# A change to a kernel

A Trainium2 kernel in raw Bass. Each change is traced through the code before it is run; then its result is given, and at the end why.

## The inputs

From the reference program:

~~~python
D_MODEL = 1024
BATCH = 1
SEQ = 256
DEPTH = 1
DEC_BATCH = 8
DEC_SEQ = 4
PAST_LEN = 2048
PAGE_SIZE = 128
ML_H = 4
ML_DK = 128
ML_DV = 128
ML_W = ML_H * ML_DV
MLSTM_CHUNK = 64
GD_H = 4
GD_DK = 128
GD_DV = 128
GD_W = GD_H * GD_DV
GD_CONV_CH = 2 * GD_H * GD_DK + GD_W
CONV_W = 4
GDN_CHUNK = 64
XA_H = 4
XA_DH = 128
XA_W = XA_H * XA_DH
MEM_LEN = 256
N_GROUPS = 4
EXPERTS_PER_GROUP = 4
N_EXPERTS = N_GROUPS * EXPERTS_PER_GROUP
TOP_K_IN_GROUP = 2
D_EXPERT = 512
EPS = 1e-6
IN_SIZES = (ML_H * ML_DK, ML_H * ML_DK, ML_W, ML_H, ML_H, ML_W,
            GD_CONV_CH, GD_H, GD_H, GD_W,
            XA_W,
            D_MODEL, D_MODEL, D_MODEL)
N_IN = sum(IN_SIZES)
kernel_name = 'hybrid_mlstm_gdn_memxattn_hmoe_step'
~~~

## The kernel

This version passes the check below. Parts that the changes do not touch are left out, as marked.

~~~python
from contextlib import ExitStack
import numpy as np
import concourse.bass as bass
from concourse import mybir
F32 = mybir.dt.float32
I32 = mybir.dt.int32
ALU = mybir.AluOpType
ACT = mybir.ActivationFunctionType
AX = mybir.AxisListType
D = 1024
KD = D // 128
SEQ, NB, DS = 256, 8, 4
NS = NB * DS
T = SEQ + NS
TILES = [(0, 128), (128, 128), (SEQ, NS)]
# ... lines 16 to 25 left out
G, EG = 4, 4
E = G * EG
SLOTS = 64
EPS = 1e-6
NEG = -1e30
RING, UNIT = 6, 4096
# ... lines 32 to 35 left out
PASSES = -(-T // SLOTS)
# ... lines 37 to 45 left out
C_ID, C_NEGP, C_NEGS, C_LVL = 0, 128, 256, 288
C_SEL = C_LVL + LEVELS * 128
C_BROW = C_SEL + H * 128
C_BCOL = C_BROW + NB * NS
C_IOTA = C_BCOL + NB
C_TRI = C_IOTA + SLOTS
C_FIRST = C_TRI + 128
C_N = C_FIRST + 3 * EG
C_RST = C_N
# ... lines 55 to 61 stand in the diff
    t[:, C_ID:C_ID + 128] = s == l
    t[:, C_NEGP:C_NEGP + 128] = np.where((s // L == l // L) & (s <= l), 0, NEG)
    t[:NS, C_NEGS:C_NEGS + NS] = np.where((s // DS == l // DS) & (s <= l), 0, NEG)[:NS, :NS]
# ... lines 65 to 78 left out
def bc(ap, *shape):
    return ap.to_broadcast(list(shape))
def build(nc, a, out):
    ctx = ExitStack()
    def sb(name, *shape):
        return ctx.enter_context(nc.sbuf_tensor(name, list(shape), F32))
    def sem(name):
        return ctx.enter_context(nc.semaphore(name))
    ring = sb("ring", 128, RING, UNIT)
    cst = sb("cst", 128, C_N)
# ... lines 89 to 94 left out
    PS = ctx.enter_context(nc.psum_tensor("PS", [128, 8, 512], F32))
    ident = cst[:, C_ID:C_ID + 128]
# ... lines 97 to 107 left out
    def place(start, *shape):
        n = int(np.prod(shape[1:]))
        assert start + n <= ARENA, (start, shape)
        v = arena[0:shape[0], start:start + n]
        if len(shape) == 3:
            v = v.rearrange("p (a b) -> p a b", b=shape[2])
        if len(shape) == 4:
            v = v.rearrange("p (a b c) -> p a b c", b=shape[2], c=shape[3])
        return v, start + n
# ... lines 117 to 133 left out
    rst = tiny(128, 3)
    negmax = tiny(128, H)
    psumx = tiny(128, H)
    COL_RS, COL_W, COL_IW, COL_EN, COL_G, COL_B, COL_EG, COL_KD = range(8)
    full = [sem(f"full{b}") for b in range(8)]
    free = [sem(f"free{b}") for b in range(8)]
# ... lines 140 to 150 left out
    def dstep(ins):
        steps["dve"] += 1
        ins.then_inc(dve_step, 1)
        nc.vector.wait_ge(dve_step, steps["dve"])
# ... lines 155 to 158 left out
    S = {}
    def sg(name):
        if name not in S:
            S[name] = sem(name)
        return S[name]
# ... lines 164 to 189 left out
    B0 = p
# ... lines 191 to 195 left out
    M0 = p
# ... lines 197 to 263 left out
    kds = cst[0:NS, C_SEL:C_SEL + W]
    vns = cst[0:NS, C_LVL + 256:C_LVL + 256 + W]
# ... lines 266 to 268 left out
    Ss[3], q = spare(q, 128, NB, DH)
    vnb[1], q = spare(q, NS, NB, DH)
# ... lines 271 to 277 stand in the diff
    assert p <= PAIR_STEP
    x2T = hT[:, :, :]
    hg, p = place(M0, 128, KD, 4 * SLOTS)
    assert PAIR_STEP + UNIT <= M0 and p <= ARENA - 3 * D
# ... lines 282 to 288 stand in the diff
    actb = brT[0][:, :, :].rearrange("p a b -> p (a b)")[:, 512:1024].rearrange("p (a b) -> p a b", a=2)
    actT = [brT[0][:, :, :].rearrange("p a b -> p (a b)")[:, 256 * j:256 * j + 256] for j in range(2)]
    actT += [cst[:, C_LVL + 256 * j:C_LVL + 256 * j + 256] for j in range(2)]
    OUT_ORDER = ((0, 0), (0, 1), (2, 0), (2, 1), (1, 0), (1, 1))
    LAST_ORDER = (2, 0, 1)
# ... lines 294 to 305 stand in the diff
    rtmp = tiny(128, 3, 4)
    rt1 = tiny(128, 12, 3)
    msk = tiny(128, 3, E)
    not_in = tiny(128, 3, EG)[:, :, 0:2 * FIRST_PAIRS]
    first_rank = tiny(128, 3, EG)[:, :, 0:2 * FIRST_PAIRS]
    rkm = tiny(128, 3, E)
    le4 = tiny(128, 3, E)
# ... lines 313 to 339 left out
    for kind, j, n in (("br", 0, 0), ("gate", 0, 0), ("gate", 0, 1), ("gate", 2, 0), ("br", 2, 0), ("gate", 2, 1),
                       ("gate", 1, 0), ("gate", 1, 1), ("br", 1, 0)):
# ... lines 342 to 354 left out
    def unit(name):
        return ring[:, unit_no[name] % RING0, :]
    GROUP = [("xT", j, (5, 6, 7, 5)[j]) for j in range(4)] + [("gu", e, e % 2) for e in range(4)]
    GROUP += [("aT", e, 2) for e in range(4)] + [("dn", j, 3 + j % 2) for j in range(4)]
    g_uses, g_count = {}, [0] * 8
# ... lines 360 to 368 stand in the diff
                   for s_ in range(8)]
    def pair_no(kind, e, g):
        return 6 * g + G_PAIRS.index(("gu", e) if kind in "gu" else ("d", e // 2))
    def gslot(kind, e, g):
        return PAIR_SLOTS[pair_no(kind, e, g) % NPAIR] + ((kind == "u") if kind in "gu" else e % 2)
    def gunits(s_):
        if s_ < RING:
            return ring[:, s_:s_ + 2, :]
        return arena[:, 0:2 * PAIR_STEP].rearrange("p (a b) -> p a b", a=2)[:, :, 0:UNIT]
    def gunit(kind, e, g):
        s_ = gslot(kind, e, g)
        return ring[:, s_, :] if s_ < RING else arena[:, (s_ - RING) * PAIR_STEP:(s_ - RING) * PAIR_STEP + UNIT]
    def pair_rows(rows, pr_, g):
        r = SLOTS * (EG * g + 2 * pr_)
        return rows[r:r + 2 * SLOTS, :]
    def z_written(pr_, p, g):
        return sg(f"z_out{pr_}"), Z_SIGNALS[pr_] * p + 16 * g
    def gready(kind, e, p, g):
        s_ = gslot(kind, e, g)
        before = slot_before[s_] // RING0 + 1
# ... lines 389 to 395 stand in the diff
    def gtaken(kind, j, p, g):
        b, n = g_order(kind, j, p, g)
        return free[b], n
    def moved(kind, j, p, g):
        b, n = g_order(kind, j, p, g)
        return free[b], n + 1
    def gbank(kind, j):
        return PS[:, g_uses[(kind, j)][0], :]
    def gfull(kind, j):
        return full[g_uses[(kind, j)][0]]
    def gfree(kind, j):
        return free[g_uses[(kind, j)][0]]
# ... lines 408 to 413 left out
    def _(pe):
        def use(name, b):
            uses[name] = (b, count[b])
            if count[b]:
                pe.wait_ge(free[b], count[b])
# ... lines 419 to 434 left out
        pe.transpose(o[:, 0:NV], vrow, ident[0:NV, 0:NV]).then_inc(full[6], 1)
        pe.wait_ge(sg("xin4"), 16)
        turn_rows(4, (2, 3))
        def samples(o, src, chunks, w, done):
# ... lines 439 to 442 left out
            ins.then_inc(done, 1)
# ... lines 444 to 456 left out
        pe.wait_ge(*taken(("xT", 4, 1)))
# ... lines 458 to 485 left out
        pe.wait_ge(*taken(("xT", 2, 1)))
# ... lines 487 to 544 left out
        for t, (t0, n) in enumerate(TILES):
# ... lines 546 to 617 left out
        pe.transpose(o[0:NB * H + H, 0:128], nst, ident).then_inc(full[3], 1)
# ... lines 619 to 645 left out
        for t, (t0, n) in enumerate(TILES):
# ... lines 647 to 710 left out
        pe.transpose(o[:, 0:128], hcs, ident).then_inc(full[7], 1)
# ... lines 712 to 763 left out
        for t, (t0, n) in enumerate(TILES):
# ... lines 765 to 894 left out
        def turn_mixed(t, hf):
# ... lines 896 to 898 left out
            if t == 2:
                pe.transpose(o[:, 0:128], mixs[:, hf, :], ident).then_inc(full[hf], 1)
# ... lines 901 to 906 left out
        for nn in range(2):
# ... lines 908 to 934 left out
        def keep_busy(n):
            pe.wait_ge(free[3], count[3])
# ... lines 937 to 959 left out
        pe.wait_ge(sg("msk"), 1)
        pe.wait_ge(sg("ones"), 1)
        o = use("rank", 2)
        for t, (t0, n) in enumerate(TILES):
# ... lines 964 to 967 left out
        for u, (t0, n) in enumerate(TILES):
# ... lines 969 to 973 left out
        def pick_rows(pr_):
            pe.wait_ge(sg("h2p"), 3)
            pe.wait_ge(sg("pick"), pr_ + 1)
            for hf in range(2):
                pe.wait_ge(*gtaken("xT", 2 * pr_ + hf, 0, 0))
# ... lines 979 to 984 left out
                ins.then_inc(gfull("xT", 2 * pr_ + hf), 1)
        def turn_slots(pr_, p, g):
# ... lines 987 to 989 left out
            pe.wait_ge(*((sg(f"xg{pr_}"), 16 * (3 * p + g)) if g else
                         (sg(f"xf{pr_}"), 16 * (p + (pr_ >= FIRST_PAIRS)))))
            for hf in range(2):
                pe.wait_ge(*gtaken("xT", 2 * pr_ + hf, p, g))
                o = gbank("xT", 2 * pr_ + hf)
                for c in range(4):
                    ins = pe.transpose(o[:, 128 * c:128 * c + 128],
                                       xg[pr_][:, 512 * hf + 128 * c:512 * hf + 128 * c + 128], ident)
                ins.then_inc(gfull("xT", 2 * pr_ + hf), 1)
        def group(p, g):
            if g == 0:
                turn_slots(0, p, 0)
            for e in range(EG):
# ... lines 1003 to 1008 stand in the diff
                    turn_act(0, p, g)
                    turn_act(1, p, g)
                if e == 3 and g < G - 1:
                    turn_slots(1, p, g + 1)
# ... lines 1013 to 1019 stand in the diff
            pe.wait_ge(*gtaken("gu", e, p, g))
            o = gbank("gu", e)
            w = gunits(gslot("g", e, g))
            for k in range(KD):
                if e % 2 == 0 and k % 4 == 0:
                    pe.wait_ge(*moved("xT", e + k // 4, p, g))
# ... lines 1026 to 1030 left out
        def turn_act(e, p, g):
            pe.wait_ge(sg("act"), (4 * p + g) * 4 + (e + 1))
            pe.wait_ge(*gtaken("aT", e, p, g))
            o = gbank("aT", e)
# ... lines 1035 to 1044 stand in the diff
                    for x in range(2):
                        pe.wait_ge(*gready("d", 2 * pr_ + x, p, g))
                pe.wait_ge(*gtaken("dn", 2 * pr_ + nn, p, g))
                o = gbank("dn", 2 * pr_ + nn)
                for c in range(4):
                    hf, cc = c // 2, c % 2
                    for x in range(2):
                        w = gunit("d", 2 * pr_ + x, g)[:, D * c + 512 * nn:D * c + 512 * nn + 512]
                        ins = pe.matmul(o[64 * x:64 * x + 64, :],
                                        actT[2 * pr_ + x][:, 128 * cc + 64 * hf:128 * cc + 64 * hf + 64], w,
                                        start=(c == 0), stop=(c == 3))
                ins.then_inc(gfull("dn", 2 * pr_ + nn), 1)
# ... lines 1057 to 1065 left out
    def _(sp):
# ... lines 1067 to 1069 left out
        sp.dma_start(ident, a["table"][:, C_ID:C_ID + 128]).then_inc(sg("id_in"), 16)
        for j in (3, 4):
            sp.dma_start(xin[:, j, :], a["mem_prompt"][0, 128 * (j - 3):128 * (j - 2), :]).then_inc(sg(f"xin{j}"), 16)
        r = 0
        for x, n in ((a["norm_mix"][0], KD), (a["mem_norm"][0], KD), (a["mlstm_norm"][0], H),
                     (a["gdn_norm"][0], 1), (a["norm_ffn"][0], KD)):
            sp.dma_start(vrow[r:r + n, :], x.rearrange("(r c) -> r c", c=128)).then_inc(sg("vrow_in"), 16)
# ... lines 1077 to 1082 left out
        for j, (t0, n) in enumerate(TILES):
            x = a["x_prompt"][0, t0:t0 + n, :] if j < 2 else a["x_sample"].rearrange("b s d -> (b s) d")
            sp.dma_start(xin[0:n, j, :], x).then_inc(sg(f"xin{j}"), 16)
        load_unit(1, *units[1])
        sp.dma_start(cst[:, C_NEGP:C_N], a["table"][:, C_NEGP:C_N]).then_inc(sg("cst_in"), 16)
# ... lines 1088 to 1092 left out
        def last_reader(q, p):
            g, j = divmod(q, 6)
            kind, e = G_PAIRS[j]
            return gfilled("gu", e, p, g) if kind == "gu" else gfilled("dn", 2 * e + 1, p, g)
        def load_pair(q, p):
            first = isinstance(p, int)
            g, j = divmod(q, 6)
            kind, e = G_PAIRS[j]
# ... lines 1101 to 1106 stand in the diff
                sp.wait_ge(sg("Ss_out"), 16 * H)
            elif s_ == 6:
                sp.wait_ge(*filled(("hbT", 2)))
                sp.wait_ge(sg("kv_out"), 32)
            else:
                for x in (s_, s_ + 1):
                    sp.wait_ge(*filled(unit_last[units[slot_before[x]][0]]))
            for kd_, ex in ((("g", e), ("u", e)) if kind == "gu" else (("d", 2 * e), ("d", 2 * e + 1))):
# ... lines 1115 to 1120 left out
                if q == 6 * G - 1:
                    sp.dma_start(dst[:, :, 0:512], src[:, :, 0:512]).then_inc(sg("d_half"), 16)
                else:
                    sp.dma_start(dst, src).then_inc(ring_full[gslot(kd_, ex, g)], 16)
            if q == NPAIR - 1:
                sp.wait_ge(sg("x_out"), 96 * (p + 1))
                for pr_ in range(FIRST_PAIRS if first else 0, 2):
                    sp.dma_start(xg[pr_], pair_rows(xrows, pr_, 0)).then_inc(sg(f"xf{pr_}"), 16)
            if q == 6 * G - 1:
                for ex in (2, 3):
                    src = a["w_exp_down"][0, EG * g + ex].rearrange("(c p) n -> p c n", p=128)
                    dst = gunit("d", ex, g).rearrange("p (c n) -> p c n", c=4)
                    sp.dma_start(dst[:, :, 512:1024], src[:, :, 512:1024]) \
                        .then_inc(ring_full[gslot("d", ex, g)], 16)
# ... lines 1135 to 1144 stand in the diff
            if n >= RING0:
                sp.wait_ge(*filled(unit_last[units[n - RING0][0]]))
            load_unit(n, name, src)
            if unit_no["gout"] <= n < unit_no["gout"] + 2:
                r = 512 * (n - unit_no["gout"])
                sp.dma_start(xrows[r:r + 512, :].rearrange("(p c) n -> p c n", p=128), bc(zrow, 128, 4, D)) \
                    .then_inc(sg("zeroed"), 16)
        load_pairs(0)
        sp.wait_ge(sg("flag"), 1)
# ... lines 1154 to 1166 stand in the diff
        small_in = sg("small_in")
        for dst, src in ((bias4[:, 0:1], a["b_igate"][0]), (bias4[:, 1:2], a["b_fgate"][0]),
                         (bias4[:, 2:3], a["dt_bias"][0]), (bias4[:, 3:4], a["a_log"][0])):
            pool.dma_start(dst, src.rearrange("(n a) -> n a", a=1)).then_inc(small_in, 16)
        pool.dma_start(brb[:, 0:G], a["b_router_group"][0].partition_broadcast(128)).then_inc(small_in, 16)
        pool.dma_start(brb[:, G:20], a["b_router_expert"][0].partition_broadcast(128)).then_inc(small_in, 16)
        pool.dma_start(rset, a["table"][0:H, C_RST:C_RST + T]).then_inc(small_in, 16)
# ... lines 1174 to 1241 left out
        for t, (t0, n) in enumerate(TILES):
            x = a["x_prompt"][0, t0:t0 + n, :] if t < 2 else a["x_sample"].rearrange("b s d -> (b s) d")
            pool.dma_start(x2[0:n, t, :], x).then_inc(sg("x2_in"), 16)
# ... lines 1245 to 1247 left out
        pool.dma_start(gfin, a["final_norm"].partition_broadcast(128)).then_inc(sg("gfin_in"), 16)
        ticks = [0]
        def waited(p):
            if not isinstance(p, int):
                pool.wait_ge(sg("tick"), POOL_TICKS * (p - 1) + (ticks[0] + 1))
                pool.tensor_tensor(tick, ident[0:1, 0:1], ident[0:1, 0:1], ALU.mult).then_inc(sg("tick"), 1)
                ticks[0] += 1
        def scatter_rows():
            for t, (t0, n) in enumerate(TILES):
                for k in range(2):
# ... lines 1258 to 1271 stand in the diff
        def slots_group(p, g):
            if g == 0:
                pool.wait_ge(sg("x_out"), 96 * (p + 1))
                for pr_ in range(2):
                    pool.wait_ge(*gfilled("xT", 2 * pr_ + 1, p, 0))
                    read_slots(pr_, p, 1)
            for pr_ in range(2):
# ... lines 1279 to 1296 stand in the diff
        pool.wait_ge(sg("sid"), 1)
        scatter_rows()
        for g in range(G):
            slots_group(0, g)
        pool.wait_ge(sg("flag"), 1)
# ... lines 1302 to 1315 stand in the diff
    @block.scalar
    def _(act):
        def run(o, i, f, **kw):
            return act.activation(o, i, f, **kw)
        act.preload_act_table_set("natural_log_exp_and_others")
# ... lines 1321 to 1330 left out
        def copy_out(name, o, i, scale=1.0, wait=True):
            if wait:
                act.wait_ge(*filled(name))
            run(o, i, ACT.Copy, scale=scale).then_inc(freed(name), 1)
        def rows_out(name, t, o, scale, f=ACT.Copy, done=None):
# ... lines 1336 to 1338 left out
            else:
                for c in range(4):
                    ins = run(o[0:NS, t, 128 * c:128 * c + 128], bank_of((name, t))[NS * c:NS * c + NS, 0:128], f,
                              scale=scale)
            ins.then_inc(done or freed((name, t)), 1)
        for name, o in (("kvK", memk), ("kvV", memv)):
            for m in range(2):
                act.wait_ge(*filled((name, m)))
                act.mul(o[:, m, :], bank_of((name, m)), rstd[:, 3 + m:4 + m]).then_inc(freed((name, m)), 1)
# ... lines 1348 to 1352 left out
        run(ROW_B, bank_of("gates")[96:100, 0:T], ACT.Exp, scale=-1.0).then_inc(sg("rowB"), 1)
        act.wait_ge(sg("rowZ"), 1)
        astep(run(ROW_E, ROW_E, ACT.Exp))
        run(ROW_E, ROW_E, ACT.Ln, bias=1.0).then_inc(sg("rowL"), 1)
        for t, (t0, n) in enumerate(TILES):
            rows_out("q", t, q_t, 1.0)
        for t, (t0, n) in enumerate(TILES):
            rows_out("k", t, k_t, QSCALE)
        act.wait_ge(sg("rowX"), 1)
        run(STK_EN, ROW_M, ACT.Exp, scale=-1.0)
# ... lines 1363 to 1365 left out
        run(STK_KD, ROW_KD, ACT.Exp).then_inc(sg("rows"), 1)
        act.preload_act_table_set("exp_and_others")
        for t, (t0, n) in enumerate(TILES):
# ... lines 1369 to 1378 left out
        for t, (t0, n) in enumerate(TILES):
# ... lines 1380 to 1388 left out
            for h in range(H):
                ins = run(dx[0:n, h * n:(h + 1) * n], bank_of(("dl", t))[0:n, h * n:(h + 1) * n], ACT.Exp,
                          bias=cols[0:n, t, COL_RS, h:h + 1])
# ... lines 1392 to 1412 left out
            run(hs4[0:n, 4, :], hs4[0:n, 3, :], ACT.Exp, scale=-0.5).then_inc(sg("ms_r"), 1)
        act.wait_ge(*filled(("haT", 2)))
        run(rowG, ROW_G, ACT.Copy).then_inc(sg("rowG"), 1)
        copy_out("nT", nrow, bank_of("nT")[0:NB * H + H, 0:128])
        act.preload_act_table_set("exp_and_others")
        def gate_out(t):
# ... lines 1419 to 1422 left out
            run(gtmp[:, 0:wd], bank_of(("gout", t))[:, 0:wd], ACT.Tanh, scale=0.5).then_inc(sg("gout_e"), 1)
# ... lines 1424 to 1429 left out
        for t, (t0, n) in enumerate(TILES):
# ... lines 1431 to 1436 left out
        for t, (t0, n) in enumerate(TILES):
# ... lines 1438 to 1446 left out
        for i in range(2):
# ... lines 1448 to 1450 left out
            for h in range(H):
                name = ("xs", i, h // 2)
                ins = run(pr[:, h, :], bank_of(name)[:, MEM * (h % 2):MEM * (h % 2) + MEM], ACT.Exp,
                          bias=negmax[:, h:h + 1], accum_out=psumx[:, h:h + 1])
# ... lines 1455 to 1490 left out
        for t, (t0, n) in enumerate(TILES):
# ... lines 1492 to 1499 left out
            run(hs4[0:n, 2:4, :], hs4[0:n, 0:2, :], ACT.Exp, scale=-0.5).then_inc(sg("gss_r"), 1)
# ... lines 1501 to 1506 left out
            for h in range(H):
                ins = run(dG[0:n, h * n:(h + 1) * n], bank_of(("dG", t))[0:n, h * n:(h + 1) * n], ACT.Exp,
                          bias=cols[0:n, t, COL_G, h:h + 1])
# ... lines 1510 to 1537 left out
            run(hs4[0:n, 7, :], hs4[0:n, 6, :], ACT.Exp, scale=-0.5).then_inc(sg("gs_r"), 1)
# ... lines 1539 to 1541 left out
        for nn in range(2):
# ... lines 1543 to 1547 left out
        def rms_x2(t, n, where):
            astep(run(where[0:n, :], x2[0:n, t, :], ACT.Square, accum_out=rst[0:n, t:t + 1]))
            astep(run(rst[0:n, t:t + 1], rst[0:n, t:t + 1], ACT.Ln, scale=1.0 / D, bias=EPS))
            run(rst[0:n, t:t + 1], rst[0:n, t:t + 1], ACT.Exp, scale=-0.5).then_inc(sg("rst"), 1)
        act.preload_act_table_set("natural_log_exp_and_others")
        for i, t in enumerate((0, 2, 1)):
# ... lines 1554 to 1557 left out
            act.wait_ge(sg("rst"), i + 1)
            act.mul(h2p[0:n, t, :].rearrange("p (c f) -> p f c", c=KD), x2[0:n, t, :].rearrange("p (f c) -> p f c", c=KD),
                    rst[0:n, t:t + 1]).then_inc(sg("h2p"), 1)
        act.wait_ge(sg("lge"), 1)
        run(rtmp, rtmp, ACT.Exp).then_inc(sg("lge_r"), 1)
        act.wait_ge(sg("top"), 1)
        run(rt1[:, 5, :], rt1[:, 4, :], ACT.Exp).then_inc(sg("top_r"), 1)
        act.preload_act_table_set("exp_and_others")
        def group(p, g):
            it = 4 * p + g
            def half_sigmoid(e):
                act.wait_ge(*gfilled("gu", e, p, g))
                act.wait_ge(sg("ea_free"), it * 4 + (e + 1))
                run(ea[:, e % 2, :], gbank("gu", e)[:, 0:256], ACT.Tanh, scale=0.5).then_inc(sg("ea"), 1)
            def act_out(e):
                act.wait_ge(*gfilled("aT", e, p, g))
                if g or not isinstance(p, int):
                    act.wait_ge(*gfilled("dn", 2 * (e // 2) + 1, p, g - 1))
# ... lines 1576 to 1605 stand in the diff
        cp = dve.tensor_copy
        marks = [0]
        def mark(sem_, n=1):
            marks[0] = (marks[0] + 1) % NSCRAP
            dve.memset(scrap[:, marks[0]:marks[0] + 1], 0.0).then_inc(sem_, n)
        dve.wait_ge(*filled("vec"))
        cp(vecT, bank_of("vec")[:, 0:NV]).then_inc(freed("vec"), 1)
        dve.wait_ge(*taken("vec"))
        for j in (3, 4, 0, 1, 2):
            n = NS if j == 2 else 128
            if j == 0:
                for i, (_, m) in enumerate(TILES):
                    dve.wait_ge(sg("rstd"), i + 1)
                    ts(xin[0:m, i, :], xin[0:m, i, :], rstd[0:m, i:i + 1], None, ALU.mult).then_inc(sg("x_norm"), 1)
            for hf in range(2):
# ... lines 1621 to 1623 left out
                dve.wait_ge(*filled(("xT", j, hf)))
                tt(dst, bank_of(("xT", j, hf))[:, 0:4 * n].rearrange("p (c l) -> p c l", c=4),
                   bc(vecT[:, g0:g0 + 4].unsqueeze(2), 128, 4, n), ALU.mult).then_inc(freed(("xT", j, hf)), 1)
# ... lines 1627 to 1635 left out
        stt(ROW_E, ROW_Z, -1.0, ROW_Z, ALU.mult, ALU.min).then_inc(sg("rowZ"), 1)
# ... lines 1637 to 1670 left out
        for t, (t0, n) in enumerate(TILES):
# ... lines 1672 to 1687 left out
        for t, (t0, n) in enumerate(TILES):
# ... lines 1689 to 1697 left out
        for t, (t0, n) in enumerate(TILES):
# ... lines 1699 to 1704 left out
        for t, (t0, n) in enumerate(TILES):
# ... lines 1706 to 1730 left out
        for t, (t0, n) in enumerate(TILES):
# ... lines 1732 to 1739 left out
            cp(qwx[:, 0:H * n], bank_of(("qwT", t))[:, 0:H * n]).then_inc(freed(("qwT", t)), 1)
# ... lines 1741 to 1756 left out
            if t < 2:
# ... lines 1758 to 1763 left out
                if t == 1:
                    cp(nst[:, NB * H:], Cp[:, :, DH]).then_inc(sg("Cp"), 1)
            else:
# ... lines 1767 to 1780 left out
                for h in range(H):
# ... lines 1782 to 1790 left out
                    cp(nst[:, h:NB * H:H], Cs[:, h, :, DH]).then_inc(sg("Cs"), 1)
# ... lines 1792 to 1819 left out
            tt(brT[0][:, :, t0:t0 + n], bank_of(("haT", t))[:, 0:H * n].rearrange("p (h l) -> p h l", h=H),
               bc(vecT[:, V_ML:V_ML + H].unsqueeze(2), 128, H, n), ALU.mult).then_inc(freed(("haT", t)), 1)
# ... lines 1822 to 1861 left out
        for i in range(2):
# ... lines 1863 to 1870 left out
            tt(pr, pr, bc(psumx.unsqueeze(2), 128, H, MEM), ALU.mult).then_inc(sg("pr"), 1)
# ... lines 1872 to 1875 left out
            cp(prT[:, 1, :], bank_of(("prT", i, 1))).then_inc(freed(("prT", i, 1)), 1)
# ... lines 1877 to 1887 left out
        ts(pr[:, 0, :], pr[:, 0, :], psumx[:, 0:1], None, ALU.mult).then_inc(sg("pr"), 1)
# ... lines 1889 to 1901 left out
        def merge_out(j, nn, t):
# ... lines 1903 to 1909 left out
            stt(dst, s, 1.0, o, ALU.add, ALU.mult).then_inc(freed(("mb", j, nn, t)), 1)
# ... lines 1911 to 1926 left out
        def masked_values(h):
            if h >= 2:
                dve.wait_ge(*filled(("So2", h - 2, 1)))
            tt(vnb[h % 2], bc(vns[:, 128 * h:128 * h + 128].unsqueeze(1), NS, NB, DH),
               bc(cst[0:NS, C_BCOL:C_BCOL + NB].unsqueeze(2), NS, NB, DH), ALU.mult).then_inc(sg("vnb"), 1)
# ... lines 1932 to 1942 left out
        for t, (t0, n) in enumerate(TILES):
# ... lines 1944 to 1971 left out
            cp(kbT[:, 0:H * n], bank_of(("kbT", t))[:, 0:H * n]).then_inc(freed(("kbT", t)), 1)
            dve.wait_ge(*filled(("qdT", t)))
            cp(qdT[:, 0:H * n], bank_of(("qdT", t))[:, 0:H * n]).then_inc(freed(("qdT", t)), 1)
# ... lines 1975 to 2060 left out
        for nn in range(2):
# ... lines 2062 to 2073 left out
        def add_out(t, nn):
            name = (("out", nn), t)
            dve.wait_ge(*filled(name))
            if t < 2:
                xx = x2[:, t, 512 * nn:512 * nn + 512]
                ins = tt(xx, xx, bank_of(name), ALU.add)
            else:
                for c in range(4):
                    xx = x2[0:NS, t, 512 * nn + 128 * c:512 * nn + 128 * c + 128]
# ... lines 2083 to 2091 left out
        for t, nn in OUT_ORDER[0:4]:
# ... lines 2093 to 2102 left out
        dve.wait_ge(sg("rst"), 3)
        dve.wait_ge(*filled("lg"))
        for t, (t0, n) in enumerate(TILES):
# ... lines 2106 to 2109 left out
        first = cst[:, C_FIRST:C_FIRST + 3 * EG]
# ... lines 2111 to 2118 left out
        tt(rtmp, LG[:, :, 0:G], w4(rt1[:, 0, :]), ALU.subtract).then_inc(sg("lge"), 1)
# ... lines 2120 to 2128 left out
        tt(rt1[:, 4, :], rt1[:, 2, :], rt1[:, 1, :], ALU.subtract).then_inc(sg("top"), 1)
        dstep(tt(oh2, oh1, oh3, ALU.add))
        tt(by_group(msk), bc(oh2.unsqueeze(2), 128, 3, G, EG), chosen, ALU.mult).then_inc(sg("msk"), 1)
# ... lines 2132 to 2139 left out
        def slot_ids(p, step):
# ... lines 2141 to 2144 left out
            step(tt(sidf, rank2, slot0, ALU.add))
            tt(sid[:, :], sidf, past, ALU.add).then_inc(sg("sid"), 1)
        def pass_weights(step):
            for k in range(2):
                ins = ts(w_in_pass.rearrange("p (t k) -> p k t", k=2)[:, k, :],
                         past.rearrange("p (t k) -> p k t", k=2)[:, k, :], 0.0, None, ALU.is_equal)
            step(ins)
            for k in range(2):
# ... lines 2153 to 2158 stand in the diff
        for t, (t0, n) in enumerate(TILES):
            ins = tt(first_rank[0:n, t, :], bank_of("rank")[0:n, E * t:E * t + 2 * FIRST_PAIRS], not_in[0:n, t, :], ALU.add)
        dstep(ins)
        for pr_ in range(FIRST_PAIRS):
            tt(pick[pr_].rearrange("p t (e j) -> p t e j", e=2),
               bc(cst[:, C_IOTA:C_IOTA + SLOTS].unsqueeze(1).unsqueeze(1), 128, 3, 2, SLOTS),
               bc(first_rank[:, :, 2 * pr_:2 * pr_ + 2].unsqueeze(3), 128, 3, 2, SLOTS), ALU.is_equal) \
                .then_inc(sg("pick"), 1)
        for t, (t0, n) in enumerate(TILES):
# ... lines 2168 to 2173 left out
        cp(flag[0:1, 0:1], rt1[0:1, 11, 0:1]).then_inc(sg("flag"), 1)
        mark(freed("rank"), 1)
        dve.wait_ge(sg("lge_r"), 1)
        dstep(dve.tensor_reduce(rt1[:, 3, :], rtmp, AX.X, ALU.add))
        dstep(dve.reciprocal(rt1[:, 3, :], rt1[:, 3, :]))
        dve.wait_ge(sg("top_r"), 1)
        dstep(ts(rt1[:, 6, :], rt1[:, 5, :], 1.0, None, ALU.add))
        dstep(dve.reciprocal(rt1[:, 6, :], rt1[:, 6, :]))
        dstep(tt(rt1[:, 6, :], rt1[:, 6, :], rt1[:, 3, :], ALU.mult))
# ... lines 2183 to 2208 stand in the diff
                stt(ee, ee, 1.0, gbank("gu", e)[:, 0:256], ALU.add, ALU.mult).then_inc(sg("silu"), 1)
                dve.wait_ge(sg("silu"), it * 4 + (e + 1))
                if e >= 2:
                    dve.wait_ge(*gfilled("aT", e - 2, p, g))
                stt(ab, ee, 0.5, gbank("gu", e)[:, 256:512], ALU.mult, ALU.mult).then_inc(sg("act"), 1)
                dve.wait_ge(sg("act"), it * 4 + (e + 1))
                mark(gfree("gu", e), 1)
                mark(sg("ea_free"), 1)
                if e == 0 and g == 0:
# ... lines 2218 to 2230 stand in the diff
            with dve.Fori(1, PASSES) as p:
                done = [0]
                def pass_step(ins):
# ... lines 2234 to 2260 stand in the diff
         ("C_p", (1, 1, H, DH, DH)), ("n_p", (1, 1, H, DH)), ("m_p", (1, 1, H)), ("S_p", (1, 1, H, DH, DH)),
         ("conv_p", (1, 1, HIST, CCH)),
         ("C_s", (1, NB, H, DH, DH)), ("n_s", (1, NB, H, DH)), ("m_s", (1, NB, H)), ("S_s", (1, NB, H, DH, DH)),
# ... lines 2264 to 2280 left out
~~~

## The check

Each version is built for the chip and then run in the instruction-level simulator with its race detector on. The run must end, and the outputs must be finite and agree with the reference within bounds. A version can fail by a data race, a semaphore race, a deadlock, NaN or inf, wrong values, a read of memory that it has not written, or a refusal by the build. The simulator fills memory that was never written with NaN and refuses most reads of bytes that still belong to an earlier tile. The race detector takes semaphore waits and drains, with what follows from them, as order. Queue order serves between TensorE's matmuls and transposes, except in the row-tile case below; on another engine it does not order a compute instruction's write after an earlier compute instruction's read, whatever the distance. It also counts as data races, when nothing orders them, two engines on one PSUM bank and 32-partition quadrant, reads included; two matmuls from different row tiles of one tiling mode into one bank and quadrant; and two Pool instructions in which different Q7 cores both read or both write the same 16 partitions, the cores being counted from each operand's start partition. A wait on an engine's compute instruction covers its earlier compute instructions. Most reads of SBUF or PSUM bytes last written under another tensor's name are refused, padding included.

## Change 1, to the kernel above

~~~diff
--- before.py
+++ after.py
@@ -55,7 +55,7 @@
 C_Z = C_RST + T
 C_ALL = C_Z + D
 NONE = 4096.0
-PASS_STEPS, POOL_TICKS = 13, 15
+PASS_STEPS, POOL_TICKS = 15, 16
 def constants():
     t = np.zeros((128, C_ALL), np.float32)
     s, l = np.arange(128)[:, None], np.arange(128)[None, :]
@@ -271,7 +271,7 @@
     x2, p = place(ARENA - 3 * D, 128, 3, D)
     sid = ctx.enter_context(nc.sbuf_tensor("sid", [128, 6], mybir.dt.uint32))
     xrows = nc.dram_tensor("moe_in", (E * SLOTS, D), F32, kind="Internal").ap()
-    zrows = nc.dram_tensor("moe_out", (E * SLOTS, D), F32, kind="Internal").ap()
+    zrows = nc.dram_tensor("moe_out", ((E - EG) * SLOTS, D), F32, kind="Internal").ap()
     hT_flat = hT[:, :, :].rearrange("p a b -> p (a b)")
     PAIR_STEP = B1
     h2p, p = place(B0, 128, 3, D)
@@ -282,7 +282,13 @@
     xg0, p = place(UNIT, 128, D)
     assert p <= B0
     xg = [xg0, hT_flat[:, 0:D]]
-    gat = ring[:, 0:2, :].rearrange("p a b -> p (a b)")[:, 0:6 * D].rearrange("p (t k n) -> p t k n", t=3, k=2)
+    turned_w = [place(UNIT + D + T * j, 128, T)[0] for j in range(2)]
+    assert UNIT + D + 2 * T <= B0
+    last_w = [hT_flat[:, 2 * D:2 * D + EG * SLOTS], place(B0 + 3 * D, 128, EG * SLOTS)[0],
+              place(PAIR_STEP + UNIT, NS, EG * SLOTS)[0]]
+    assert B0 + 3 * D + EG * SLOTS <= PAIR_STEP and PAIR_STEP + UNIT + EG * SLOTS <= M0
+    yrows = ring[:, 4:6, :].rearrange("p a b -> p (a b)")[:, 0:3 * D].rearrange("p (t n) -> p t n", t=3)
+    scaled = [xg[0][:, 0:512], xg[0][:, 512:1024], xg[1][:, 0:512]]
     gfin = cst[:, C_LVL + 512:C_LVL + 512 + D]
     assert C_LVL + 512 + D <= C_BCOL
     outp = [hT_flat[:, D:2 * D], brT[2][:, :, :].rearrange("p a b -> p (a b)")[:, 0:D]]
@@ -294,12 +300,15 @@
     route = brT[1][:, :, :].rearrange("p a b -> p (a b)")
     sel = route[:, 0:6 * E].rearrange("p (t k e) -> p t k e", t=3, k=2)
     prod = route[:, 6 * E:12 * E].rearrange("p (t k e) -> p t k e", t=3, k=2)
-    slot0, rank2, past, sidf, w_in_pass = (route[:, 12 * E + 8 * j:12 * E + 8 * j + 6] for j in range(5))
+    slot0, rank2, past, sidf, w_in_pass, w_low = (route[:, 12 * E + 8 * j:12 * E + 8 * j + 6] for j in range(6))
     ea = route[:, 256:768].rearrange("p (a b) -> p a b", a=2)
     FIRST_PAIRS = 2
     pick = [route[:, 768:768 + 6 * SLOTS].rearrange("p (t n) -> p t n", t=3),
             place(UNIT + D, 128, 3, 2 * SLOTS)[0]][0:FIRST_PAIRS]
     LG = tiny(128, 3, 20)
+    half_ss, half_bias, half_ss2 = (LG[:, :, j] for j in range(3))
+    last_cmb = LG[:, :, 4:8]
+    last_rank = LG[:, :, 8:12]
     oh = tiny(128, 3, 4)
     oh1 = tiny(128, 3, 4)
     oh2 = tiny(128, 3, 4)
@@ -360,9 +369,15 @@
     for kind, j, b in GROUP:
         g_uses[(kind, j)] = (b, g_count[b])
         g_count[b] += 1
+    LAST = [("pT", 0, 5), ("pT", 1, 6), (("y", 0), 0, 7), (("y", 0), 1, 5), (("y", 0), 2, 6),
+            (("y", 1), 0, 0), (("y", 1), 1, 1), (("y", 1), 2, 2)]
+    l_uses, l_count = {}, [0] * 8
+    for kind, j, b in LAST:
+        l_uses[(kind, j)] = (b, l_count[b])
+        l_count[b] += 1
     g_base = [0] * 8
     G_PAIRS = [("gu", 0), ("gu", 1), ("gu", 2), ("gu", 3), ("d", 0), ("d", 1)]
-    Z_SIGNALS = (16 * G, 16 * (G - 1))
+    Z_SIGNALS = (16 * (G - 1), 16 * (G - 1))
     PAIR_SLOTS = [6, 4, 2, 0]
     NPAIR = len(PAIR_SLOTS)
     slot_before = [max((n for n in range(NU) if n % RING0 == s_), default=-1) if s_ < RING0 else -1
@@ -389,7 +404,25 @@
         return ring_full[s_], p * (16 * 6 * G // NPAIR) + 16 * (before + pair_no(kind, e, g) // NPAIR + 1)
     def g_order(kind, j, p, g):
         b, n = g_uses[(kind, j)]
-        return b, (4 * p + g) * g_count[b] + (g_base[b] + n)
+        return b, p * (4 * g_count[b] + l_count[b]) + (g * g_count[b] + g_base[b] + n)
+    def l_order(kind, j, p):
+        b, n = l_uses[(kind, j)]
+        return b, p * (4 * g_count[b] + l_count[b]) + (4 * g_count[b] + g_base[b] + n)
+    def lfilled(kind, j, p):
+        b, n = l_order(kind, j, p)
+        return full[b], n + 1
+    def ltaken(kind, j, p):
+        b, n = l_order(kind, j, p)
+        return free[b], n
+    def lmoved(kind, j, p):
+        b, n = l_order(kind, j, p)
+        return free[b], n + 1
+    def lbank(kind, j):
+        return PS[:, l_uses[(kind, j)][0], :]
+    def lfull(kind, j):
+        return full[l_uses[(kind, j)][0]]
+    def lfree(kind, j):
+        return free[l_uses[(kind, j)][0]]
     def gfilled(kind, j, p, g):
         b, n = g_order(kind, j, p, g)
         return full[b], n + 1
@@ -1003,6 +1036,8 @@
                 gate_up(e, p, g)
                 if e == 1 and g == 0:
                     turn_slots(1, p, 0)
+                if e == 0 and g == G - 1:
+                    turn_weights(p)
                 if e == 1 and g < G - 1:
                     turn_slots(0, p, g + 1)
                 if e == 2:
@@ -1013,7 +1048,33 @@
             turn_act(2, p, g)
             down(0, p, g)
             turn_act(3, p, g)
-            down(1, p, g)
+            if g < G - 1:
+                down(1, p, g)
+                return
+            for nn in range(2):
+                to_tokens(0, nn, p)
+            for nn in range(2):
+                down(1, p, g, (nn,))
+                to_tokens(1, nn, p)
+        def turn_weights(p):
+            pe.wait_ge(sg("last_w"), p + 1)
+            for pr_ in range(2):
+                pe.wait_ge(*ltaken("pT", pr_, p))
+                o = lbank("pT", pr_)
+                for t, (t0, n) in enumerate(TILES):
+                    ins = pe.transpose(o[:, t0:t0 + n], last_w[t][0:n, 128 * pr_:128 * pr_ + 128], ident[0:n, 0:n])
+                ins.then_inc(lfull("pT", pr_), 1)
+        def to_tokens(pr_, nn, p):
+            pe.wait_ge(*lmoved("pT", pr_, p))
+            pe.wait_ge(*moved("dn", 2 * pr_ + nn, p, G - 1))
+            for t in LAST_ORDER:
+                t0, n = TILES[t]
+                if pr_ == 0:
+                    pe.wait_ge(*ltaken(("y", nn), t, p))
+                ins = pe.matmul(lbank(("y", nn), t)[0:n, :], turned_w[pr_][:, t0:t0 + n],
+                                outp[pr_][:, 512 * nn:512 * nn + 512], start=(pr_ == 0), stop=(pr_ == 1))
+                if pr_:
+                    ins.then_inc(lfull(("y", nn), t), 1)
         def gate_up(e, p, g):
             pe.wait_ge(*gready("g", e, p, g))
             pe.wait_ge(*gready("u", e, p, g))
@@ -1035,10 +1096,10 @@
             for c in range(2):
                 ins = pe.transpose(o[:, 128 * c:128 * c + 128], actb[:, e % 2, 128 * c:128 * c + 128], ident)
             ins.then_inc(gfull("aT", e), 1)
-        def down(pr_, p, g):
+        def down(pr_, p, g, halves=(0, 1)):
             for e in (2 * pr_, 2 * pr_ + 1):
                 pe.wait_ge(*moved("aT", e, p, g))
-            for nn in range(2):
+            for nn in halves:
                 if (g, pr_, nn) == (G - 1, 1, 0):
                     pe.wait_ge(sg("d_half"), 32 * (p + 1))
                 else:
@@ -1101,6 +1162,8 @@
             s_ = PAIR_SLOTS[q % NPAIR]
             if q >= NPAIR:
                 sp.wait_ge(*last_reader(q - NPAIR, p))
+            elif not first and s_ == 4:
+                sp.wait_ge(sg("passed"), p)
             elif not first:
                 sp.wait_ge(*last_reader(q - NPAIR + 6 * G, p - 1))
             elif s_ == 4:
@@ -1135,10 +1198,6 @@
         def load_pairs(p):
             for q in range(1 if isinstance(p, int) else 0, 6 * G):
                 load_pair(q, p)
-            for nn in range(2):
-                sp.wait_ge(*moved("dn", 2 + nn, p, G - 1))
-                sp.dma_start(pair_rows(zrows, 1, G - 1)[:, 512 * nn:512 * nn + 512],
-                             outp[1][:, 512 * nn:512 * nn + 512]).then_inc(sg("z_last"), 16)
         for n, (name, src) in enumerate(units[2:], 2):
             if n == NU - 1:
                 load_pair(0, 0)
@@ -1154,13 +1213,14 @@
         most = sp.value_load(flag[0:1, 0:1], min_val=0, max_val=T)
         with sp.If(most > SLOTS):
             with sp.Fori(1, PASSES) as p:
-                sp.wait_ge(sg("added"), p)
                 load_pairs(p)
+            sp.wait_ge(sg("passed"), PASSES)
         for i, t in enumerate(LAST_ORDER):
             t0, n = TILES[t]
             y = out["y_prompt"][0, t0:t0 + n, :] if t < 2 else out["y_sample"].rearrange("b s d -> (b s) d")
             sp.wait_ge(sg("y"), i + 1)
-            sp.dma_start(y, x2[0:n, t, :]).then_inc(sg("y_out"), 16)
+            sp.wait_ge(sg("y_first"), i + 1)
+            sp.dma_start(y, yrows[0:n, t, :]).then_inc(sg("y_out"), 16)
         sp.wait_ge(sg("y_out"), 48)
     @block.gpsimd
     def _(pool):
@@ -1258,14 +1318,19 @@
                     pool.indirect_dma_start(xrows, bass.IndirectOffsetOnAxis(sid[0:n, 2 * t + k:2 * t + k + 1], 0),
                                             h2p[0:n, t, :], None, bounds_check=E * SLOTS - 1, oob_is_err=False) \
                         .then_inc(sg("x_out"), 16)
-        def gather_rows(signal):
-            for t in LAST_ORDER:
+        def gather_rows(p):
+            for pr_ in range(2):
+                pool.wait_ge(*gfilled("xT", 2 * pr_ + 1, p, G - 1))
+            for i, t in enumerate(LAST_ORDER):
                 n = TILES[t][1]
+                if i or not isinstance(p, int):
+                    pool.wait_ge(sg("rows_added"), 3 * p + i)
+                waited(p)
                 for k in range(2):
-                    pool.indirect_dma_start(gat[0:n, t, k, :], None, zrows,
+                    pool.indirect_dma_start(xg[k][0:n, :], None, zrows,
                                             bass.IndirectOffsetOnAxis(sid[0:n, 2 * t + k:2 * t + k + 1], 0),
-                                            bounds_check=E * SLOTS - 1, oob_is_err=False) \
-                        .then_inc(sg(f"{signal}{t}"), 16)
+                                            bounds_check=(E - EG) * SLOTS - 1, oob_is_err=False) \
+                        .then_inc(sg("rows_in"), 16)
         def read_slots(pr_, p, g):
             waited(p)
             pool.dma_start(xg[pr_], pair_rows(xrows, pr_, g)).then_inc(sg(f"xg{pr_}"), 16)
@@ -1279,18 +1344,16 @@
                 if g + 2 < G:
                     pool.wait_ge(*gfilled("xT", 2 * pr_ + 1, p, g + 1))
                     read_slots(pr_, p, g + 2)
+            if g == G - 1:
+                for pr_ in range(2):
+                    pool.wait_ge(sg(f"z_out{pr_}"), Z_SIGNALS[pr_] * (p + 1))
+                gather_rows(p)
+                return
             for pr_ in range(2):
-                if (g, pr_) == (G - 1, 1):
-                    continue
                 for nn in range(2):
                     pool.wait_ge(*moved("dn", 2 * pr_ + nn, p, g))
                 waited(p)
                 pool.dma_start(pair_rows(zrows, pr_, g), outp[pr_]).then_inc(sg(f"z_out{pr_}"), 16)
-            if g == G - 1:
-                for pr_ in range(2):
-                    pool.wait_ge(sg(f"z_out{pr_}"), Z_SIGNALS[pr_] * (p + 1))
-                pool.wait_ge(sg("z_last"), 32 * (p + 1))
-                waited(p)
         pool.memset(tick, 0.0).then_inc(sg("tick"), 1)
         pool.wait_ge(sg("zeroed"), 32)
         pool.wait_ge(sg("h2p"), 3)
@@ -1302,14 +1365,12 @@
         most = pool.value_load(flag[0:1, 0:1], min_val=0, max_val=T)
         with pool.If(most > SLOTS):
             with pool.Fori(1, PASSES) as p:
-                gather_rows("gat")
                 pool.wait_ge(sg("sid"), p + 1)
                 waited(p)
                 scatter_rows()
                 for g in range(G):
                     slots_group(p, g)
                 assert ticks[0] == POOL_TICKS
-        gather_rows("last")
         for s, n in (("Ss_out", 16 * H), ("kv_out", 32), ("memk_out", 32), ("m_out", 32), ("n_out", 32), ("tail_out", 32),
                      ("gfin_in", 16), ("wr_in", 32)):
             pool.wait_ge(sg(s), n)
@@ -1576,30 +1637,67 @@
                 run(actT[e], gbank("aT", e)[:, 0:256], ACT.Copy).then_inc(gfree("aT", e), 1)
             def down_out(pr_):
                 act.wait_ge(*gfilled("dn", 2 * pr_, p, g))
-                if g or not isinstance(p, int):
+                if g:
                     act.wait_ge(*z_written(pr_, p, g))
+                elif not isinstance(p, int):
+                    act.wait_ge(*lfilled(("y", 0), LAST_ORDER[-1], p - 1))
                 run(outp[pr_][:, 0:512], gbank("dn", 2 * pr_), ACT.Copy).then_inc(gfree("dn", 2 * pr_), 1)
+            def weights_out(pr_):
+                act.wait_ge(*lfilled("pT", pr_, p))
+                run(turned_w[pr_], lbank("pT", pr_)[:, 0:T], ACT.Copy).then_inc(lfree("pT", pr_), 1)
+            def norm(i, t):
+                n = TILES[t][1]
+                act.wait_ge(*lmoved(("y", 1), t, p))
+                run(yrows[0:n, t, 0:512], x2[0:n, t, 512:1024], ACT.Square, accum_out=half_ss2[0:n, t:t + 1]) \
+                    .then_inc(sg("norm_step"), 1)
+                act.wait_ge(sg("norm_step"), 6 * p + (2 * i + 1))
+                act.wait_ge(sg("half_bias"), p + 1)
+                run(rst[0:n, t:t + 1], half_ss2[0:n, t:t + 1], ACT.Ln, scale=1.0 / D, bias=half_bias[0:n, t:t + 1]) \
+                    .then_inc(sg("norm_step"), 1)
+                act.wait_ge(sg("norm_step"), 6 * p + (2 * i + 2))
+                run(rst[0:n, t:t + 1], rst[0:n, t:t + 1], ACT.Exp, scale=-0.5).then_inc(sg("last_rst"), 1)
+            def first_out(t, done):
+                n = TILES[t][1]
+                act.wait_ge(sg("last_rst"), 3 * p + done)
+                act.wait_ge(sg("scaled"), 3 * p + done)
+                act.mul(yrows[0:n, t, 0:512], scaled[t][0:n, :], rst[0:n, t:t + 1]).then_inc(sg("y_first"), 1)
             for e in range(3):
                 half_sigmoid(e)
+                if e == 0 and g == G - 1:
+                    weights_out(0)
+                    weights_out(1)
             act_out(0)
             act_out(1)
             half_sigmoid(3)
+            if g == G - 1:
+                act.preload_act_table_set("natural_log_exp_and_others")
             act_out(2)
             down_out(0)
             act_out(3)
             down_out(1)
+            if g == G - 1:
+                for t in LAST_ORDER:
+                    n = TILES[t][1]
+                    act.wait_ge(*lmoved(("y", 0), t, p))
+                    ins = run(yrows[0:n, t, 512:1024], x2[0:n, t, 0:512], ACT.Square, accum_out=half_ss[0:n, t:t + 1])
+                    ins.then_inc(sg("half_ss"), 1)
+                act.wait_ge(*gfilled("dn", 3, p, g))
+                act.wait_ge(*z_written(1, p, g))
+                run(outp[1][:, 512:1024], gbank("dn", 3), ACT.Copy).then_inc(gfree("dn", 3), 1)
+                for i, t in enumerate(LAST_ORDER):
+                    norm(i, t)
+                    if i:
+                        first_out(LAST_ORDER[i - 1], i)
+                first_out(LAST_ORDER[2], 3)
         for g in range(G):
             group(0, g)
         act.wait_ge(sg("flag"), 1)
         most = act.value_load(flag[0:1, 0:1], min_val=0, max_val=T)
         with act.If(most > SLOTS):
             with act.Fori(1, PASSES) as p:
+                act.preload_act_table_set("exp_and_others")
                 for g in range(G):
                     group(p, g)
-        act.preload_act_table_set("natural_log_exp_and_others")
-        for i, t in enumerate(LAST_ORDER):
-            act.wait_ge(sg("x3"), i + 1)
-            rms_x2(t, TILES[t][1], xg[0])
     @block.vector
     def _(dve):
         tt, ts, stt = dve.tensor_tensor, dve.tensor_scalar, dve.scalar_tensor_tensor
@@ -2153,6 +2251,7 @@
                 ins = tt(w_in_pass.rearrange("p (t k) -> p k t", k=2)[:, k, :],
                          w_in_pass.rearrange("p (t k) -> p k t", k=2)[:, k, :], rt1[:, 6 + k, :], ALU.mult)
             step(ins)
+            step(stt(w_low, slot0, float((E - EG) * SLOTS), w_in_pass, ALU.is_lt, ALU.mult))
         dstep(dve.memset(first_rank, 0.0))
         dstep(ts(not_in, msk[:, :, 0:2 * FIRST_PAIRS], 0.0, NONE, ALU.is_equal, ALU.mult))
         dve.wait_ge(*filled("rank"))
@@ -2183,26 +2282,52 @@
         dstep(tt(rt1[:, 7, :], rt1[:, 6, :], rt1[:, 5, :], ALU.mult))
         pass_weights(dstep)
         mark(sg("ea_free"), 2)
-        def add_rows(t, signal, p, step):
+        def last_choices():
+            by_choice = rt1[:, 6:8, :].rearrange("p k t -> p t k")
+            last_sel = sel[:, :, :, E - EG:E]
+            lp = prod[:, :, :, 0:EG]
+            dstep(tt(lp, last_sel, bc(by_choice.unsqueeze(3), 128, 3, 2, EG), ALU.mult))
+            dstep(tt(last_cmb, lp[:, :, 0, :], lp[:, :, 1, :], ALU.add))
+            dstep(ts(last_rank, msk[:, :, E - EG:E], 0.0, NONE, ALU.is_equal, ALU.mult))
+            dstep(tt(last_rank, last_rank, rkm[:, :, E - EG:E], ALU.add))
+        def last_weights():
+            for t, (t0, n) in enumerate(TILES):
+                for e in range(EG):
+                    ins = ts(last_w[t][0:n, SLOTS * e:SLOTS * e + SLOTS], cst[0:n, C_IOTA:C_IOTA + SLOTS],
+                             last_rank[0:n, t, e:e + 1], last_cmb[0:n, t, e:e + 1], ALU.is_equal, ALU.mult)
+            ins.then_inc(sg("last_w"), 1)
+        def add_rows(i, p, step):
+            t = LAST_ORDER[i]
             n = TILES[t][1]
-            dve.wait_ge(sg(f"{signal}{t}"), 32 * p)
+            dve.wait_ge(sg("rows_in"), 96 * p + 32 * (i + 1))
             xx = x2[0:n, t, :]
-            step(stt(xx, gat[0:n, t, 0, :], w_in_pass[0:n, 2 * t:2 * t + 1], xx, ALU.mult, ALU.add))
-            ins = stt(xx, gat[0:n, t, 1, :], w_in_pass[0:n, 2 * t + 1:2 * t + 2], xx, ALU.mult, ALU.add)
-            if signal == "last":
-                ins.then_inc(sg("x3"), 1)
-            else:
-                step(ins)
+            for k in range(2):
+                step(stt(xx, xg[k][0:n, :], w_low[0:n, 2 * t + k:2 * t + k + 1], xx, ALU.mult, ALU.add))
+            mark(sg("rows_added"), 1)
+        def add_tokens(t, nn, p):
+            n = TILES[t][1]
+            xx = x2[0:n, t, 512 * nn:512 * nn + 512]
+            dve.wait_ge(*lfilled(("y", nn), t, p))
+            tt(xx, xx, lbank(("y", nn), t)[0:n, :], ALU.add).then_inc(lfree(("y", nn), t), 1)
+        def scale_first(t, p):
+            n = TILES[t][1]
+            dve.wait_ge(*lmoved(("y", 0), t, p))
+            tt(scaled[t][0:n, :], x2[0:n, t, 0:512], gfin[0:n, 0:512], ALU.mult).then_inc(sg("scaled"), 1)
         def slots_out(pr_, p, g):
             for hf in range(2):
                 j = 2 * pr_ + hf
                 dve.wait_ge(*gfilled("xT", j, p, g))
                 tt(hg[:, 4 * hf:4 * hf + 4, 128 * pr_:128 * pr_ + 128], gbank("xT", j).rearrange("p (c l) -> p c l", c=4),
                    bc(gffn[:, 4 * hf:4 * hf + 4].unsqueeze(2), 128, 4, 128), ALU.mult).then_inc(gfree("xT", j), 1)
-        def group(p, g):
+        def group(p, g, step):
             it = 4 * p + g
             if g == 0:
                 slots_out(0, p, 0)
+            if g == 1:
+                if isinstance(p, int):
+                    last_choices()
+                    dve.wait_ge(sg("gfin_in"), 16)
+                last_weights()
             for e in range(EG):
                 ee, ab = ea[:, e % 2, :], actb[:, e % 2, :]
                 dve.wait_ge(sg("ea"), it * 4 + (e + 1))
@@ -2218,13 +2343,33 @@
                     slots_out(1, p, 0)
                 if e % 2 and g < G - 1:
                     slots_out(e // 2, p, g + 1)
+                if e and g == G - 1:
+                    add_rows(e - 1, p, step)
             for pr_ in range(2):
+                if (g, pr_) == (G - 1, 1):
+                    for t in LAST_ORDER:
+                        add_tokens(t, 0, p)
+                    for t in LAST_ORDER:
+                        scale_first(t, p)
+                    continue
                 dve.wait_ge(*gfilled("dn", 2 * pr_ + 1, p, g))
-                if g or not isinstance(p, int):
+                if g:
                     dve.wait_ge(*z_written(pr_, p, g))
                 cp(outp[pr_][:, 512:1024], gbank("dn", 2 * pr_ + 1)).then_inc(gfree("dn", 2 * pr_ + 1), 1)
+            if g == G - 1:
+                dve.wait_ge(sg("half_ss"), 3 * p + 3)
+                ts(half_bias, half_ss, 1.0 / D, EPS, ALU.mult, ALU.add).then_inc(sg("half_bias"), 1)
+                for t in LAST_ORDER:
+                    add_tokens(t, 1, p)
+                for i, t in enumerate(LAST_ORDER):
+                    n = TILES[t][1]
+                    dve.wait_ge(sg("last_rst"), 3 * p + (i + 1))
+                    stt(yrows[0:n, t, 512:1024], x2[0:n, t, 512:1024], rst[0:n, t:t + 1], gfin[0:n, 512:1024],
+                        ALU.mult, ALU.mult).then_inc(sg("y"), 1)
+                dve.wait_ge(sg("y_first"), 3 * p + 3)
+                mark(sg("passed"), 1)
         for g in range(G):
-            group(0, g)
+            group(0, g, dstep)
         dve.wait_ge(sg("flag"), 1)
         most = dve.value_load(flag[0:1, 0:1], min_val=0, max_val=T)
         with dve.If(most > SLOTS):
@@ -2234,27 +2379,13 @@
                     done[0] += 1
                     ins.then_inc(sg("pass_step"), 1)
                     dve.wait_ge(sg("pass_step"), PASS_STEPS * (p - 1) + done[0])
-                for t in LAST_ORDER:
-                    add_rows(t, "gat", p, pass_step)
-                mark(sg("added"), 1)
                 pass_step(ts(rank2, rank2, -float(SLOTS), None, ALU.add))
+                pass_step(ts(last_rank, last_rank, -float(SLOTS), None, ALU.add))
                 slot_ids(p, pass_step)
                 pass_weights(pass_step)
+                for g in range(G):
+                    group(p, g, pass_step)
                 assert done[0] == PASS_STEPS
-                for g in range(G):
-                    group(p, g)
-        def final_norm(t):
-            n = TILES[t][1]
-            dve.wait_ge(sg("rst"), 4 + LAST_ORDER.index(t))
-            stt(x2[0:n, t, :], x2[0:n, t, :], rst[0:n, t:t + 1], gfin[0:n, :], ALU.mult, ALU.mult) \
-                .then_inc(sg("y"), 1)
-        add_rows(2, "last", 1, dstep)
-        add_rows(0, "last", 1, dstep)
-        dve.wait_ge(sg("gfin_in"), 16)
-        final_norm(2)
-        add_rows(1, "last", 1, dstep)
-        final_norm(0)
-        final_norm(1)
     ctx.close()
 _OUTS = [("y_prompt", (1, SEQ, D)), ("y_sample", (NB, DS, D)),
          ("mem_k", (1, 1, MEM, H, DH)), ("mem_v", (1, 1, MEM, H, DH)),
~~~

### Trace

1. Hunks in order.
- `PASS_STEPS, POOL_TICKS` become 15, 16.
- `zrows` shrinks to 768 rows.
- `gat` goes; new `turned_w`, `last_w`, `yrows` (ring slot 4), `scaled` (views of `xg`).
- New `w_low` in `route`; `half_ss`, `half_bias`, `half_ss2`, `last_cmb`, `last_rank` are views of `LG`.
- `LAST` gives banks 5,6 (pT), 7,5,6 (y0), 0,1,2 (y1); `Z_SIGNALS` (48, 48); `g_order` stride grows; `l_*` helpers.
- PE: `turn_weights`, `to_tokens`, `down` by halves.
- SP: `passed` waits; `z_last`, `added` go; output comes from `yrows`.
- Pool: `gather_rows` moves into group 3 and writes `xg`.
- ACT: `weights_out`, `norm`, `first_out`, squares.
- DVE: `w_low`, `last_choices`, `last_weights`, `add_rows`, `add_tokens`, `scale_first`; `final_norm` goes.

2. Constants. Pool ticks per pass: 1 before the scatter; g=0: 2+2+2; g=1: 2+2; g=2: 2; g=3: 3 gathers. Total 16. DVE steps: the old 13 held six add steps; `last_rank` and `w_low` add two, giving 15. Both asserts agree.

3. Bank counts. `g_count` is 2,2,4,2,2,2,1,1 for banks 0..7. `ltaken("pT",0,0)` asks `free[5] >= g_base+8`. Is that reachable at g=3, e=0? Group 3's xT uses (n=0 and 1, indices 6 and 7) are turned during g=2 and freed by `slots_out(e // 2, p, g + 1)`, so the count is 8. Bank 6 likewise reaches 4. y0 then takes bank 7 (free 4), bank 5 (free 9, after `weights_out(0)`), bank 6 (free 5). y1 asks banks 0, 1 for 8 (last `mark(gfree("gu", e))`) and bank 2 for 16 (`act_out(3)`). Each y tile owns a bank with one start/stop group, so `down` on banks 3, 4 in between clears none of its bits. Outputs are at most 512 columns; pT writes 288.

4. Cycle check at g=3. PE runs `to_tokens(0,0)`, `(0,1)`, `down(1,0)`, `to_tokens(1,0)`, `down(1,1)`, `to_tokens(1,1)`. `(0,1)` needs dn 1 moved by DVE, which happens before `add_tokens`. `down(1,0)` needs bank 3 freed by `down_out(0)`. ACT's `down_out(1)` frees dn 2, y0 fills, DVE adds, ACT squares, then copies dn 3, then y1 fills. `half_bias` needs only `half_ss >= 3`. DVE's `add_rows` needs Pool's gathers, which need `z_out >= 48` (group 2 stores) and xT of group 3. No cycle appears.

5. Overwrite of `turned_w` over `pick[1]` (both at `UNIT + D`): ACT writes after `lfilled("pT")`, which follows PE's `pick_rows` reads on PE's queue and covers them. `last_w[0]` sits at `hT_flat[2048:2304]`, beyond `xg[1]` and `outp[0]`, and ends exactly at 8·288. DVE writes it at g=1, after waits on g=0 banks that cover PE's earlier `hT` reads. Earlier users of the `last_w[1]`, `last_w[2]` bytes are in lines left out.

6. `LG` aliases. `last_choices` writes columns 4:12 at g=1, after many `dstep` waits that cover DVE's earlier `LG` reads. `half_ss` is written by ACT after waits on DVE's `lfree`. `rkm` and `sel` writers are left out. `msk` is written on all 128 partitions.

7. Gathers into `xg`. Pool waits `gfilled("xT", 1/3, p, 3)`, so PE has read `xg`. Tile i+1 waits `rows_added >= 3p+i`, marked after both stepped `stt`. `rows_in` counts 32 per tile; the next pair cannot issue before DVE passed its wait, so 32, 64, 96 are each met by one set. Rows of last-group slots (id ≥ 768) are skipped and keep finite stale `xg` data; `w_low` is 0 there. Pass p's first `xf` load into `xg` waits `x_out`, but `scaled` also lives there: load q=3 follows q=1's `passed >= p` wait on SP, and `passed` follows `y_first`. Pool's `read_slots` follows through `xT` of group 0. This closes.

8. `scaled` writes against `add_rows` reads of `xg`: stepped on DVE. `first_out` for LAST_ORDER[0]=2 waits `scaled >= 1`, in the same order as `scale_first`. Sound.

9. `yrows` is `ring[:, 4, 0:3072]`. Which pair last uses slot 4? `PAIR_SLOTS[q % 4] == 4` for q=1,5,…,21; q=21 is g=3, j=3, ("gu",3). ACT's first write waits `lmoved(y0)`, downstream of PE's y0 matmul, later than `gate_up(3)`. Covered. Pairs 22, 23 use slots 2 and 0. The reload in pass p waits `passed`.

10. ACT neighbours on `yrows`. The square loop writes `yrows[t, 512:]` as junk; DVE's final `stt` overwrites it after `half_ss >= 3`. `norm` writes junk to `yrows[t, 0:512]` and waits `norm_step`; `first_out` overwrites later, ordered. Across passes ACT's pass p+1 junk follows DVE's `y` writes via `passed` and the weight loads.

11. `rst`. `norm` Ln writes `rst[t]`; earlier readers include the `h2p` `act.mul` (PE and Pool wait `h2p` 3, and ACT waits PE afterward) and, in later passes, `first_out` and the DVE `stt`, both before `passed`. Exp follows a `norm_step` wait: counts 6p+1…6p+6. `first_out` waits `last_rst`.

12. `x2` across passes. ACT squares read `x2`; the next pass's `add_rows` writes it after DVE waited `half_ss`, `last_rst` and `y_first`. DVE's own `scale_first` and final `stt` reads precede stepped instructions of the next pass, whose waits cover them. `add_tokens(t,1)` writes columns 512:, and the final `stt` reads them: order comes through `last_rst`, which follows ACT's `lmoved(y1)`. Closed.

13. `outp` reuse. At g=3 `down_out(0)` waits `z_out0 >= 48p+48`. At p≥1, g=0, ACT waits y0 of tile 1 of pass p−1 filled, covering PE's nn=0 reads of both `outp`. DVE's `cp(outp[pr_][:, 512:])` at g=0 lost its wait; DVE earlier waited `lfilled(y1)`, covering PE's nn=1 reads, and the z stores through `rows_in`. ACT's dn 3 copy in pass p−1 precedes through y1. `z_written` for g=1: 48p+16, matching three stores per pass.

14. `last_w` rewrite in pass p≥1 follows DVE's y waits, after PE's transposes. `last_rank` is stepped by −64; `last_cmb` uses unmasked weights, with the pass chosen by `is_equal` to iota. Non-members stay near 4096−256, never matching. `prod` is rewritten by `lp` while `slot_ids` may read it in later passes; those lines are left out. `rt1[:, 6:8]` is unchanged after step `rt1[:, 7]`.

15. SP output. After the loop `passed >= PASSES` (5): one mark in pass 0 plus four. Without the loop, `y` and `y_first` reach i+1 in LAST_ORDER for both. With it, the waits at 1..3 are already met by increments ordered before `passed`. The DMA then reads final `yrows`.

16. Values and operands. Norm: ln(ss2/D + ss1/D + EPS), correct. `to_tokens` sums both pairs' slots; empty slots carry weight 0 against finite outputs from zeroed `xrows`. Each DVE op has one PSUM input. Gathered `zrows` rows with id < 768 are all written in each pass. Tanh is finished before the table switch; Copy is in every set. `w_low` at 232:238 stays below `ea` at 256.

17. Weighing. No printed line gives a fault. The riskiest access is the junk write into `yrows` over ring slot 4, closed by `act.wait_ge(*lmoved(("y", 0), t, p))` and by `sp.wait_ge(sg("passed"), p)`. Remaining doubt lies in the left-out placement asserts and `slot_ids`. The version is expected to pass.

Verdict before the run: it passes the check (chance of passing: 66 in 100).

### Result

The version passed the check.

## Why change 1 passed

A near version failed with a data race:

~~~text
PsumBankConflict: PSUM bank conflict (core 0): DVE READ(PS) and the earlier Activation READ(PS) both use PSUM bank 4, partitions 0-31, and nothing orders them: the earlier instruction is Activation instruction #308 and engine DVE is only synchronized with Activation instructions through #304.
Prior Instruction I-5581 : ACT Activation wait:S[full4]>=38 out=[dt.float32@brT2_set+512:[[1152, 128], [1, 256]]] in=[dt.float32@PS_set+2048:[[4096, 128], [1, 256]], 0, 1, 0] func=ActivationFunctionType.Copy  update:S[dn_half]++1
[cut]
~~~

From that version to this one:

~~~diff
--- before.py
+++ after.py
@@ -1068,6 +1068,4 @@
             pe.wait_ge(*lmoved("pT", pr_, p))
             pe.wait_ge(*moved("dn", 2 * pr_ + nn, p, G - 1))
-            if (pr_, nn) == (1, 1):
-                pe.wait_ge(sg("dn_half"), p + 1)
             for t in LAST_ORDER:
                 t0, n = TILES[t]
@@ -1685,5 +1683,6 @@
                     ins.then_inc(sg("half_ss"), 1)
                 act.wait_ge(*gfilled("dn", 3, p, g))
-                run(outp[1][:, 512:768], gbank("dn", 3)[:, 0:256], ACT.Copy).then_inc(sg("dn_half"), 1)
+                act.wait_ge(*z_written(1, p, g))
+                run(outp[1][:, 512:1024], gbank("dn", 3), ACT.Copy).then_inc(gfree("dn", 3), 1)
                 for i, t in enumerate(LAST_ORDER):
                     norm(i, t)
@@ -2351,13 +2350,12 @@
                     for t in LAST_ORDER:
                         add_tokens(t, 0, p)
-                    scale_first(LAST_ORDER[0], p)
+                    for t in LAST_ORDER:
+                        scale_first(t, p)
+                    continue
                 dve.wait_ge(*gfilled("dn", 2 * pr_ + 1, p, g))
                 if g:
                     dve.wait_ge(*z_written(pr_, p, g))
-                c0 = 256 if (g, pr_) == (G - 1, 1) else 0
-                cp(outp[pr_][:, 512 + c0:1024], gbank("dn", 2 * pr_ + 1)[:, c0:512]).then_inc(gfree("dn", 2 * pr_ + 1), 1)
+                cp(outp[pr_][:, 512:1024], gbank("dn", 2 * pr_ + 1)).then_inc(gfree("dn", 2 * pr_ + 1), 1)
             if g == G - 1:
-                for t in LAST_ORDER[1:]:
-                    scale_first(t, p)
                 dve.wait_ge(sg("half_ss"), 3 * p + 3)
                 ts(half_bias, half_ss, 1.0 / D, EPS, ALU.mult, ALU.add).then_inc(sg("half_bias"), 1)
~~~

The most fragile place was the evacuation of `gbank("dn", 3)`, which is bank 4 (`("dn", j, 3 + j % 2)` with j=3), in the last group. The near version split it between two engines. ACT copied `gbank("dn", 3)[:, 0:256]`, and DVE copied columns from `c0 = 256`. Both waited on `gfilled("dn", 3, p, g)`, that is `full[4]`; DVE also waited on `z_written(1, p, g)`, which covers the group 2 store and not ACT's copy, so nothing ordered one read against the other. The message names that pair: ACT's I-5581 waits on `full4`, reads 256 columns at `PS_set+2048` (4·512) and updates `dn_half`, and the DVE read shares bank 4, partitions 0-31.

The deciding rule stands in the check's text and in the Trainium skill, "PSUM — Partial Sum Buffer". Two engines on one bank and quadrant collide, read against read and at disjoint columns too, so message and page agree.

In the passing version the `continue` under `if (g, pr_) == (G - 1, 1):` takes DVE off that bank. ACT alone runs `run(outp[1][:, 512:1024], gbank("dn", 3), ACT.Copy).then_inc(gfree("dn", 3), 1)`, which gives the single free that `moved("dn", 3, …)` in `to_tokens` awaits. DVE's previous read of bank 4, dn 1, is ordered before it through PE's `gtaken` wait in `down`. On the chip: not run.

The trace in hindsight. Step 4 came closest to the deciding point ("then copies dn 3" on ACT alone), and step 13 ordered that copy. The trace never asked whether two engines read bank 4 after one fill. Step 17 ranked the `yrows` junk write as riskiest, while the near version broke on bank 4. Step 2's 15 was inferred from the old constant and the left-out `slot_ids`. Steps 5, 6 and 14 rested on left-out lines (earlier users of `last_w[1]` and `last_w[2]`, the `rkm` and `sel` writers, `prod` reuse). The pass settles the build asserts; the later-pass doubts are settled only if the `most > SLOTS` branch ran, which no message shows.

To carry over. When a change moves or splits the evacuation of a PSUM bank between ScalarE and VectorE, list every reader of each fill: a shared wait on the `full` semaphore orders both after TensorE but not against each other, and disjoint columns of one bank and quadrant still collide.
